# A change to a kernel

A Trainium2 kernel in Tile. Each change is traced through the code before it is run; then its result is given, and at the end why.

## The inputs

From the reference program:

~~~python
D_MODEL = 1024
BATCH = 1
SEQ = 1024
DEPTH = 1
CHUNK = 64
D_MIX = D_MODEL
EPS = 1e-6
GM_WIDTH = D_MIX // 4
GM_HEADS = 4
GM_HEAD_DIM = GM_WIDTH // GM_HEADS
GM_BLOCK = 128
CV_WIDTH = D_MIX // 4
CV_KERNEL = 31
DN_WIDTH = D_MIX // 2
DN_HEAD_DIM = 128
DN_HEADS = DN_WIDTH // DN_HEAD_DIM
DN_CONV = 4
D_FF = -(-8 * D_MODEL // (3 * 256)) * 256
SPLIT_SIZES = (GM_WIDTH, GM_WIDTH, CV_WIDTH, CV_WIDTH,
               DN_WIDTH, DN_WIDTH, DN_WIDTH, DN_WIDTH, DN_HEADS, DN_HEADS)
D_PROJ = 2 * GM_WIDTH + 2 * CV_WIDTH + 4 * DN_WIDTH + 2 * DN_HEADS
kernel_name = "hybrid_gmlp_conv_deltanet_block"
_first_inputs = setup_inputs
_narrow_inputs = setup_inputs
~~~

The reference program's inputs, by name, type and shape:

~~~text
x: float32 [1, 1024, 1024]
mix_norm_g: float32 [1, 1024]
w_in: float32 [1, 1024, 3080]
gm_ln_g: float32 [1, 256]
gm_ln_b: float32 [1, 256]
gm_ws: float32 [1, 4, 128, 128]
gm_bs: float32 [1, 4, 128]
cv_dw_w: float32 [1, 31, 256]
cv_dw_b: float32 [1, 256]
cv_ln_g: float32 [1, 256]
cv_ln_b: float32 [1, 256]
dn_conv_w: float32 [1, 4, 1536]
dn_a_log: float32 [1, 4]
dn_dt_bias: float32 [1, 4]
dn_norm_g: float32 [1, 128]
w_out: float32 [1, 1024, 1024]
ffn_norm_g: float32 [1, 1024]
w_gate: float32 [1, 1024, 2816]
w_up: float32 [1, 1024, 2816]
w_down: float32 [1, 2816, 1024]
final_norm_g: float32 [1024]
~~~

## The kernel

This version passes the check below. Parts that the changes do not touch are left out, as marked.

~~~python
from contextlib import ExitStack
import concourse.bass as bass
import concourse.tile as tile
from concourse import mybir
from concourse.masks import make_identity, make_upper_triangular
from concourse._compat import with_exitstack
F32 = mybir.dt.float32
F32R = mybir.dt.float32r
BF16 = mybir.dt.bfloat16
AF = mybir.ActivationFunctionType
ALU = mybir.AluOpType
PSUM = bass.MemoryType.PSUM
DRAM = bass.MemoryType.DRAM
P = 128
T = 1024
D = 1024
H = 512
KT = 8
NC = 8
NH = 4
EPS = 1e-6
NEG = -1e30
FT = 22
GROUPS = [4, 4, 4, 4, 4, 2]
V_MIXG, V_FFNG, V_FING = 0, 8, 16
V_DWB, V_LNG, V_LNB, V_NG, V_BS = 24, 26, 28, 30, 31
V_CONV, V_DW = 35, 83
V_ALL = 145
@with_exitstack
def tile_kernel(ctx: ExitStack, tc: tile.TileContext, xT, xtok, wt, wub, wv, wout, wg, wu, wd, wdl,
                vecs, rows, wsT, out):
    nc = tc.nc
    PE, ACT, DVE, POOL = nc.tensor, nc.scalar, nc.vector, nc.gpsimd
    const = ctx.enter_context(tc.tile_pool(name="const", bufs=1))
# ... lines 35 to 41 stand in the diff
    paux = ctx.enter_context(tc.tile_pool(name="paux", bufs=4, space=PSUM))
    def dt(name, dtype=F32):
        return dp.tile([P, H], dtype, tag="d", name=name)
    def d3(name, dtype=F32):
        return dp.tile([P, NH, P], dtype, tag="d", name=name)
    def c4(name, shape):
        return c4p.tile(shape, F32, tag="c4", name=name)
    def mm_ps(name):
        return pmm.tile([P, H], F32, tag="mm", name=name)
    def aux3(name):
        return paux.tile([P, NH, P], F32, tag="aux", name=name)
    def aux(name):
        return paux.tile([P, H], F32, tag="aux", name=name)
    def f32(ap):
        return ap.bitcast(F32)
    def split(src, name):
        hi, lo = dt(f"{name}_h", F32R), dt(f"{name}_l", F32R)
        ACT.copy(hi, src)
        DVE.tensor_tensor(lo, src, f32(hi), op=ALU.subtract)
        return hi, lo
    vec = const.tile([P, V_ALL], F32, name="vec")
    nc.sync.dma_start(vec, vecs)
    ident = const.tile([P, P], F32, name="ident")
    make_identity(nc, ident)
    identb = const.tile([P, P], BF16, name="identb")
    DVE.tensor_copy(identb, ident)
    tri = const.tile([P, P], F32, name="tri")
    make_upper_triangular(nc, tri, val=1.0, diag=True)
    maskneg = const.tile([P, P], BF16, name="maskneg")
    mtmp = const.tile([P, P], F32, name="mtmp")
    POOL.memset(mtmp, 0.0)
    POOL.affine_select(out=mtmp, in_=mtmp, compare_op=ALU.is_ge, fill=NEG, base=0,
                       pattern=[[1, P]], channel_multiplier=-1)
    DVE.tensor_copy(maskneg, mtmp)
    ones = const.tile([P, P], F32, name="ones")
# ... lines 77 to 90 stand in the diff
            ACT.activation(hi, s, AF.Copy, scale=vec[:, V_MIXG + kt:V_MIXG + kt + 1])
# ... lines 92 to 136 stand in the diff
            for a, b in ((hi, xh), (hi, xl), (lo, xh)):
                for hf in range(2):
                    PE.matmul(ps[hf], lhsT=a[:, kt * P:(kt + 1) * P], rhs=b[kt][hf],
                              start=(kt == 0 and a is hi and b is xh), stop=(kt == KT - 1 and a is lo))
# ... lines 141 to 147 stand in the diff
        w = lambda m: vec[:, V_CONV + 4 * ct + m:V_CONV + 4 * ct + m + 1]
        DVE.tensor_scalar(acc, pre[:, 1:1 + T], w(0), None, op0=ALU.mult)
# ... lines 150 to 175 stand in the diff
    for c in range(NC):
        hf, i = divmod(c, NH)
        ps = mm_ps(f"pu{c}")
        for kt in range(KT):
            hi, lo = wparts[kt // 3]
            o = (kt % 3) * 264
            for a, b in ((xh, hi), (xl, hi), (xh, lo)):
                PE.matmul(ps[:, 0:264], lhsT=a[kt][hf][:, i * P:(i + 1) * P], rhs=b[:, o:o + 264],
# ... lines 184 to 238 stand in the diff
    DVE.scalar_tensor_tensor(az, z, -1.0, z, op0=ALU.mult, op1=ALU.max)
    e = const.tile([P, NC, NH], F32, name="e")
    ACT.activation(e, az, AF.Exp, scale=-1.0)
    s1 = const.tile([P, NC, NH], F32, name="s1")
    DVE.tensor_scalar(s1, e, 2.0, None, op0=ALU.add)
    DVE.reciprocal(s1, s1)
    DVE.tensor_tensor(s1, s1, e, op=ALU.mult)
    s2 = const.tile([P, NC, NH], F32, name="s2")
    DVE.tensor_tensor(s2, s1, s1, op=ALU.mult)
    pl = const.tile([P, NC, NH], F32, name="pl")
    DVE.tensor_scalar(pl, s2, 1.0 / 19, None, op0=ALU.mult)
    for m in (17, 15, 13, 11, 9, 7, 5, 3):
        DVE.scalar_tensor_tensor(pl, pl, 1.0 / m, s2, op0=ALU.add, op1=ALU.mult)
    DVE.scalar_tensor_tensor(pl, pl, 1.0, s1, op0=ALU.add, op1=ALU.mult)
    DVE.tensor_scalar(z, z, 0.0, None, op0=ALU.max)
    DVE.scalar_tensor_tensor(pl, pl, 2.0, z, op0=ALU.mult, op1=ALU.add)
    ea = const.tile([P, NH], F32, name="ea")
    ACT.activation(ea, rowb[:, 512:516], AF.Exp)
    la = const.tile([P, NC, NH], F32, name="la")
    DVE.scalar_tensor_tensor(la, pl, -1.0, ea[:, None, :].to_broadcast([P, NC, NH]), op0=ALU.mult, op1=ALU.mult)
    beta = const.tile([P, NC, NH], F32, name="beta")
# ... lines 260 to 272 stand in the diff
    ngam = const.tile([P, NC, NH], F32, name="ngam")
    DVE.tensor_scalar(ngam, gps[:, 0], -1.0, None, op0=ALU.mult)
    ekd = const.tile([P, NC, NH], F32, name="ekd")
    DVE.tensor_tensor(ekd, gps[:, 1], ngam, op=ALU.add)
    ACT.activation(ekd, ekd, AF.Exp)
    egl = const.tile([P, NC, NH], F32, name="egl")
    ACT.activation(egl, gps[:, 1], AF.Exp)
# ... lines 280 to 287 stand in the diff
        hf, i = divmod(c, NH)
        cs = slice(i * P, (i + 1) * P)
        pa = aux3(f"grow{c}")
        for h in range(NH):
            PE.matmul(pa[:, h], lhsT=la[:, c, h:h + 1].to_broadcast([P, P]), rhs=tri, start=(h == 0), stop=False,
                      skip_group_check=True)
        eg = d3(f"eg{c}")
        ACT.activation(eg, pa, AF.Exp)
        PE.matmul(pa, lhsT=identb, rhs=maskneg[:, None, :].to_broadcast([P, NH, P]), start=False, stop=True,
                  skip_group_check=True)
        DT = d3(f"DT{c}")
        for h in range(NH):
            ACT.activation(DT[:, h], pa[:, h], AF.Exp, bias=ngam[:, c, h:h + 1])
        pk = aux3(f"kk{c}")
        for h in range(NH):
            PE.matmul(pk[:, h], lhsT=kh[hf][:, h, cs], rhs=kh[hf][:, h, cs], start=True, stop=True)
        lt = d3(f"lt{c}")
        for h in range(NH):
            DVE.scalar_tensor_tensor(lt[:, h], pk[:, h], bk[:, c, h:h + 1], DT[:, h], op0=ALU.mult, op1=ALU.mult)
        nc.sync.dma_start(LTd[c], lt)
        for b in range(4):
            bs = slice(b * 32, (b + 1) * 32)
            p0 = c * 16 + b * 4
            nc.sync.dma_start(blk[p0:p0 + 4], LTd[c, bs, :, bs].rearrange("j h i -> h j i"))
        pq = aux3(f"qk{c}")
        for h in range(NH):
            PE.matmul(pq[:, h], lhsT=kh[hf][:, h, cs], rhs=qh[hf][:, h, cs], start=True, stop=True)
        DVE.tensor_tensor(DT, pq, DT, op=ALU.mult)
        nc.sync.dma_start(QKd[c], DT)
        POOL.tensor_tensor(qh[hf][:, :, cs], qh[hf][:, :, cs], eg, op=ALU.mult)
# ... lines 318 to 333 stand in the diff
        ACT.activation(acc, acc, AF.Silu)
        for hf in range(2):
            pt = aux3(f"vt{h}{hf}")
            for i in range(NH):
                c = hf * NH + i
# ... lines 339 to 401 stand in the diff
        if c < NC - 1:
            pS = aux3(f"S{c}")
            for h in range(NH):
                PE.matmul(pS[:, h], lhsT=kd[:, h], rhs=u[:, h], start=True, stop=True)
            S = d3(f"Sn{c}")
            if c == 0:
                DVE.tensor_copy(S, pS)
            else:
                for h in range(NH):
                    DVE.scalar_tensor_tensor(S[:, h], So[:, h], egl[:, c, h:h + 1], pS[:, h],
                                             op0=ALU.mult, op1=ALU.add)
        po = aux3(f"o{c}")
        for h in range(NH):
# ... lines 415 to 431 stand in the diff
        g = c4(f"cg{j}", [P, T])
        for hf in range(2):
            hs = slice(hf * H, (hf + 1) * H)
            DVE.tensor_tensor(g[:, hs], pg[hf], rbc[:, hs], op=ALU.mult)
        ACT.activation(g, g, AF.Sigmoid)
        POOL.tensor_tensor(g, g, rbc, op=ALU.mult)
        pa = proj(load_w(wt[j], f"wca{j}"), f"pca{j}")
        y = c4(f"cy{j}", [P, T + 30])
        POOL.memset(y[:, 0:30], 0.0)
# ... lines 441 to 452 stand in the diff
    for c in range(NC):
        hf, i = divmod(c, NH)
        ps = aux(f"cvt{c}")
        for j in range(2):
            PE.transpose(ps[:, j * P:(j + 1) * P], ycv[j][:, c * P:(c + 1) * P], ident)
        ACT.copy(ytk[hf][:, i], ps[:, 0:256])
        st = sp.tile([P, 6], F32, name="st")
        DVE.bn_stats(st, ytk[hf][:, i])
        DVE.bn_aggr(mvc[:, c], st)
    rstd_of(cr, mvc, "c")
    for c in range(NC):
# ... lines 464 to 471 stand in the diff
            y = dt(f"ybt{j}{hf}")
# ... lines 473 to 486 stand in the diff
        mix = []
        for kt in range(4):
            t = dt(f"yab{kt}{hf}")
# ... lines 490 to 501 stand in the diff
            if n % 4 == 0:
                x1[hf][n // 4] = kqp.tile([P, NH, H], F32, tag="kq", name=f"x1{hf}{n}")
            hi, lo = load_w(wout[n], f"wo{hf}{n}")
            xr = dt(f"xr{hf}{n}")
            nc.sync.dma_start(xr, xT[n, :, hf * H:(hf + 1) * H])
            ps = mm_ps(f"po{hf}{n}")
            for kt in range(KT):
                mh, ml = mix[kt]
                for a, b in ((hi, mh), (hi, ml), (lo, mh)):
                    PE.matmul(ps, lhsT=a[:, kt * P:(kt + 1) * P], rhs=b,
                              start=(kt == 0 and a is hi and b is mh), stop=(kt == KT - 1 and a is lo))
            dst = x1[hf][n // 4][:, n % 4]
            DVE.tensor_tensor(dst, ps, xr, op=ALU.add)
            if n == 0:
                ACT.activation(acc, dst, AF.Square)
            else:
                ACT.activation(xr, dst, AF.Square)
                POOL.tensor_tensor(acc, acc, xr, op=ALU.add)
        ps = aux(f"ssx{hf}")
        PE.matmul(ps, lhsT=ones, rhs=acc, start=True, stop=True)
        ACT.activation(acc, ps, AF.Sqrt, bias=epsc, scale=1.0 / D)
        DVE.reciprocal(acc, acc)
        for n in range(KT):
            t = dt(f"h2{hf}{n}")
            DVE.scalar_tensor_tensor(t, x1[hf][n // 4][:, n % 4], vec[:, V_FFNG + n:V_FFNG + n + 1], acc,
                                     op0=ALU.mult, op1=ALU.mult)
            h2[n][hf] = split(t, f"h2s{hf}{n}")
    def gate_up(f, hf, wgt, wut):
        pss = []
        for hi, lo in (wgt, wut):
            ps = mm_ps(f"ff{f}{hf}")
            for kt in range(KT):
                mh, ml = h2[kt][hf]
                for a, b in ((hi, mh), (hi, ml), (lo, mh)):
# ... lines 536 to 545 stand in the diff
        ff = {}
        for fp in range(f0, f0 + gn):
            ws = (load_w(wg[fp], f"wg{fp}"), load_w(wu[fp], f"wu{fp}"))
            for hf in range(2):
                ff[fp, hf] = gate_up(fp, hf, *ws)
        if not last:
            for n2 in range(4):
                hi, lo = load_w(wd[gi, n2], f"wd{gi}{n2}")
                for n in (2 * n2, 2 * n2 + 1):
                    for hf in range(2):
                        ps = mm_ps(f"pd{gi}{n}{hf}")
                        for k in range(gn):
                            o = ((n % 2) * gn + k) * P
                            fh, fl = ff[f0 + k, hf]
                            for a, b in ((hi, fh), (hi, fl), (lo, fh)):
                                PE.matmul(ps, lhsT=a[:, o:o + P], rhs=b, start=(k == 0 and a is hi and b is fh),
                                          stop=(k == gn - 1 and a is lo))
                        dst = x1[hf][n // 4][:, n % 4]
                        DVE.tensor_tensor(dst, ps, dst, op=ALU.add)
        else:
            wl = [load_w(wdl[i], f"wdl{i}") for i in range(2)]
            for hf in range(2):
                acc = dt(f"sqf{hf}")
                for n in range(KT):
                    hi, lo = wl[n // 4]
                    ps = mm_ps(f"pd{gi}{n}{hf}")
                    for k in range(gn):
                        o = ((n % 4) * gn + k) * P
                        fh, fl = ff[f0 + k, hf]
                        for a, b in ((hi, fh), (hi, fl), (lo, fh)):
                            PE.matmul(ps, lhsT=a[:, o:o + P], rhs=b, start=(k == 0 and a is hi and b is fh),
                                      stop=(k == gn - 1 and a is lo))
                    dst = x1[hf][n // 4][:, n % 4]
                    DVE.tensor_tensor(dst, ps, dst, op=ALU.add)
                    if n == 0:
                        ACT.activation(acc, dst, AF.Square)
                    else:
                        t = dt(f"sqt{hf}{n}")
                        ACT.activation(t, dst, AF.Square)
                        POOL.tensor_tensor(acc, acc, t, op=ALU.add)
                ps = aux(f"ssf{hf}")
                PE.matmul(ps, lhsT=ones, rhs=acc, start=True, stop=True)
                ACT.activation(acc, ps, AF.Sqrt, bias=epsc, scale=1.0 / D)
                DVE.reciprocal(acc, acc)
                for n in range(KT):
                    t = dt(f"out{hf}{n}")
                    DVE.scalar_tensor_tensor(t, x1[hf][n // 4][:, n % 4], vec[:, V_FING + n:V_FING + n + 1], acc,
                                             op0=ALU.mult, op1=ALU.mult)
                    nc.sync.dma_start(out[n * P:(n + 1) * P, hf * H:(hf + 1) * H], t)
        f0 += gn
def _layout(np, i):
    def c(a):
        return np.ascontiguousarray(a)
    def tiles(w):
        k, n = w.shape
        return c(w.reshape(k // P, P, n // P, P).transpose(2, 1, 0, 3)).reshape(n // P, P, k)
    def col(a):
        return c(a.reshape(-1, P).T)
    x = i["x"][0]
    w = i["w_in"][0]
    ub = np.concatenate([w[:, 0:256], w[:, 3072:3080]], axis=1).reshape(KT, P, 264).transpose(1, 0, 2)
    wub = np.zeros((3, P, 1024), np.float32)
    for g, (a, b) in enumerate(((0, 3), (3, 6), (6, 8))):
        wub[g, :, 0:(b - a) * 264] = ub[:, a:b].reshape(P, -1)
    wv = c(w[:, 256:512].reshape(2, 4, P, 256).transpose(0, 2, 1, 3)).reshape(2, P, 1024)
    d = i["w_down"][0]
    d5 = d[0:20 * P].reshape(5, 4, P, 4, 2, P)
    wd = c(d5.transpose(0, 3, 2, 4, 1, 5)).reshape(5, 4, P, 1024)
    dl = d[20 * P:].reshape(2, P, 2, 4, P)
    wdl = c(dl.transpose(2, 1, 3, 0, 4)).reshape(2, P, 1024)
    conv = i["dn_conv_w"][0].reshape(4, 12, P).transpose(2, 1, 0).reshape(P, 48)
    dw = i["cv_dw_w"][0].reshape(31, 2, P).transpose(2, 1, 0).reshape(P, 62)
    vecs = np.concatenate([col(i["mix_norm_g"][0]), col(i["ffn_norm_g"][0]), col(i["final_norm_g"]),
                           col(i["cv_dw_b"][0]), col(i["cv_ln_g"][0]), col(i["cv_ln_b"][0]),
                           col(i["dn_norm_g"][0]), c(i["gm_bs"][0].T), conv, dw], axis=1)
    rows = np.concatenate([i["gm_ln_g"][0], i["gm_ln_b"][0], i["dn_a_log"][0], i["dn_dt_bias"][0]])[None]
    return {
        "xT": c(x.T).reshape(KT, P, T), "xtok": c(x).reshape(NC, P, D),
        "wt": tiles(w[:, 512:3072]), "wub": wub, "wv": wv, "wout": tiles(i["w_out"][0]),
        "wg": tiles(i["w_gate"][0]), "wu": tiles(i["w_up"][0]), "wd": wd, "wdl": wdl,
        "vecs": c(vecs), "rows": c(rows), "wsT": c(i["gm_ws"][0].transpose(2, 0, 1)),
    }
def kernel(**inputs):
# ... lines 629 to 635 left out
    for name, a in _layout(_np, {k: _np.asarray(v) for k, v in inputs.items()}).items():
        arrays[f"in_{name}_dram"] = a
        args.append(nc.dram_tensor(f"in_{name}_dram", a.shape, _mybir.dt.from_np(a.dtype), kind="ExternalInput").ap())
    args.append(nc.dram_tensor("out_0_dram", (D, T), F32, kind="ExternalOutput").ap())
# ... lines 640 to 642 left out
    return _np.ascontiguousarray(r.results[0]["out_0_dram"].T).reshape(1, T, D)
~~~

## The check

Each version is built for the chip and then run in the instruction-level simulator with its race detector on. The run must end, and the outputs must be finite and agree with the reference within bounds. A version can fail by a data race, a semaphore race, a deadlock, NaN or inf, wrong values, a read of memory that it has not written, or a refusal by the build. The simulator fills memory that was never written with NaN and refuses most reads of bytes that still belong to an earlier tile. Tile gives a tile its slot at its first write; tiles of one tag take their slots in the order in which the code first writes them, while other ready work may be reordered; a deadlock over slots is found when the kernel is built. The race detector takes semaphore waits and drains, with what follows from them, as order. Queue order serves between TensorE's matmuls and transposes, except in the row-tile case below; on another engine it does not order a compute instruction's write after an earlier compute instruction's read, whatever the distance. It also counts as data races, when nothing orders them, two engines on one PSUM bank and 32-partition quadrant, reads included; two matmuls from different row tiles of one tiling mode into one bank and quadrant; and two Pool instructions in which different Q7 cores both read or both write the same 16 partitions, the cores being counted from each operand's start partition. A wait on an engine's compute instruction covers its earlier compute instructions. Most reads of SBUF or PSUM bytes last written under another tensor's name are refused, padding included.

## Change 1, to the kernel above

~~~diff
--- before.py
+++ after.py
@@ -35,7 +35,7 @@
     wp = ctx.enter_context(tc.tile_pool(name="wp", bufs=3))
     kqp = ctx.enter_context(tc.tile_pool(name="kqp", bufs=4))
     c4p = ctx.enter_context(tc.tile_pool(name="c4p", bufs=6))
-    dp = ctx.enter_context(tc.tile_pool(name="dp", bufs=50))
+    dp = ctx.enter_context(tc.tile_pool(name="dp", bufs=48))
     sp = ctx.enter_context(tc.tile_pool(name="sp", bufs=2))
     dram = ctx.enter_context(tc.tile_pool(name="dram", bufs=1, space=DRAM))
     pmm = ctx.enter_context(tc.tile_pool(name="pmm", bufs=4, space=PSUM))
@@ -77,14 +77,34 @@
     DVE.memset(ones, 1.0)
     epsc = const.tile([P, 1], F32, name="epsc")
     DVE.memset(epsc, EPS)
-    maskA = const.tile([P, P], F32, name="maskA")
-    DVE.memset(maskA, 0.0)
-    DVE.memset(maskA[0:32, 32:64], 1.0)
-    DVE.memset(maskA[64:96, 96:128], 1.0)
     xh, xl = [[None, None] for _ in range(KT)], [[None, None] for _ in range(KT)]
+    def split_w(hi, lo, raw):
+        ACT.copy(hi, raw)
+        DVE.tensor_tensor(lo, raw, f32(hi), op=ALU.subtract)
+    def w_tiles(name):
+        return (wp.tile([P, 1024], F32R, tag="hi", name=f"{name}_h"),
+                wp.tile([P, 1024], F32R, tag="lo", name=f"{name}_l"))
+    def load_w(src, name, n=1024):
+        raw = wp.tile([P, 1024], F32, tag="raw", name=f"{name}_r", bufs=2)
+        hi, lo = w_tiles(name)
+        nc.sync.dma_start(raw[:, 0:n], src)
+        split_w(hi[:, 0:n], lo[:, 0:n], raw[:, 0:n])
+        return hi, lo
+    NS = 3
+    w0 = [w_tiles(f"wk{h}") for h in range(NS)]
+    w0r = [c4(f"wkr{h}", [P, 1024]) for h in range(NS)]
+    ps0 = [[(mm_ps if h < 2 else aux)(f"pk{h}{hf}") for hf in range(2)] for h in range(NS)]
     for kt in range(KT):
+        if kt % 2 == 0:
+            for h in range(NS):
+                ws = slice(kt * P, (kt + 2) * P)
+                nc.sync.dma_start(w0r[h][:, ws], wt[8 + h, :, ws])
         raw = c4(f"xraw{kt}", [P, T])
         nc.sync.dma_start(raw, xT[kt])
+        if kt % 2 == 0:
+            for h in range(NS):
+                ws = slice(kt * P, (kt + 2) * P)
+                split_w(w0[h][0][:, ws], w0[h][1][:, ws], w0r[h][:, ws])
         for hf in range(2):
             hi, lo = dt(f"xh{kt}{hf}", F32R), dt(f"xl{kt}{hf}", F32R)
             s = raw[:, hf * H:(hf + 1) * H]
@@ -92,45 +112,41 @@
             DVE.scalar_tensor_tensor(lo, s, vec[:, V_MIXG + kt:V_MIXG + kt + 1], f32(hi),
                                      op0=ALU.mult, op1=ALU.subtract)
             xh[kt][hf], xl[kt][hf] = hi, lo
-    def load_w(src, name, n=1024):
-        raw = wp.tile([P, 1024], F32, tag="raw", name=f"{name}_r", bufs=2)
-        hi = wp.tile([P, 1024], F32R, tag="hi", name=f"{name}_h")
-        lo = wp.tile([P, 1024], F32R, tag="lo", name=f"{name}_l")
-        nc.sync.dma_start(raw[:, 0:n], src)
-        ACT.copy(hi[:, 0:n], raw[:, 0:n])
-        DVE.tensor_tensor(lo[:, 0:n], raw[:, 0:n], f32(hi[:, 0:n]), op=ALU.subtract)
-        return hi, lo
+        for h in range(NS):
+            hi, lo = w0[h]
+            for a, b in ((hi, xh), (hi, xl), (lo, xh)):
+                for hf in range(2):
+                    PE.matmul(ps0[h][hf], lhsT=a[:, kt * P:(kt + 1) * P], rhs=b[kt][hf],
+                              start=(kt == 0 and a is hi and b is xh), stop=(kt == KT - 1 and a is lo))
     rowb = const.tile([P, 520], F32, name="rowb")
     wsm = const.tile([P, NH, P], F32, name="wsm")
     r = const.tile([P, NC], F32, name="r")
     rbc = const.tile([P, T], F32, name="rbc")
-    def token_scale():
-        row1 = const.tile([1, 520], F32, name="row1")
-        nc.sync.dma_start(row1, rows)
-        POOL.partition_broadcast(rowb, row1, channels=P)
-        nc.sync.dma_start(wsm, wsT)
-        for h in range(NH):
-            POOL.affine_select(out=wsm[:, h], in_=wsm[:, h], compare_op=ALU.is_ge, fill=0.0, base=0,
-                               pattern=[[1, P]], channel_multiplier=-1)
-        ss = const.tile([P, NC], F32, name="ss")
-        for c in range(NC):
-            xt = c4(f"xtok{c}", [P, T])
-            nc.sync.dma_start(xt, xtok[c])
-            if c % 2:
-                ACT.activation(xt, xt, AF.Square, accum_out=ss[:, c:c + 1])
-            else:
-                DVE.scalar_tensor_tensor(xt, xt, 1.0, xt, op0=ALU.mult, op1=ALU.mult,
-                                         accum_out=ss[:, c:c + 1])
-        rt = const.tile([P, NC], F32, name="rt")
-        ACT.activation(rt, ss, AF.Sqrt, bias=epsc, scale=1.0 / D)
-        DVE.reciprocal(r, rt)
-        for hf in range(2):
-            ps = aux3(f"rb{hf}")
-            for i in range(NH):
-                c = hf * NH + i
-                PE.matmul(ps[:, i], lhsT=r[:, c:c + 1].to_broadcast([P, P]), rhs=ident, start=True, stop=True)
-            DVE.tensor_copy(rbc[:, hf * H:(hf + 1) * H], ps.rearrange("p a b -> p (a b)"))
-    def proj(wtile, name, xs=None):
+    row1 = const.tile([1, 520], F32, name="row1")
+    ss = const.tile([P, NC], F32, name="ss")
+    for c in range(NC):
+        xt = c4(f"xtok{c}", [P, T])
+        nc.sync.dma_start(xt, xtok[c])
+        if c % 2:
+            ACT.activation(xt, xt, AF.Square, accum_out=ss[:, c:c + 1])
+        else:
+            DVE.scalar_tensor_tensor(xt, xt, 1.0, xt, op0=ALU.mult, op1=ALU.mult, accum_out=ss[:, c:c + 1])
+    rt = const.tile([P, NC], F32, name="rt")
+    ACT.activation(rt, ss, AF.Sqrt, bias=epsc, scale=1.0 / D)
+    DVE.reciprocal(r, rt)
+    for hf in range(2):
+        ps = aux3(f"rb{hf}")
+        for i in range(NH):
+            c = hf * NH + i
+            PE.matmul(ps[:, i], lhsT=r[:, c:c + 1].to_broadcast([P, P]), rhs=ident, start=True, stop=True)
+        DVE.tensor_copy(rbc[:, hf * H:(hf + 1) * H], ps.rearrange("p a b -> p (a b)"))
+    nc.sync.dma_start(row1, rows)
+    POOL.partition_broadcast(rowb, row1, channels=P)
+    nc.sync.dma_start(wsm, wsT)
+    for h in range(NH):
+        POOL.affine_select(out=wsm[:, h], in_=wsm[:, h], compare_op=ALU.is_ge, fill=0.0, base=0,
+                           pattern=[[1, P]], channel_multiplier=-1)
+    def proj(wtile, name):
         hi, lo = wtile
         ps = [mm_ps(f"{name}_{hf}") for hf in range(2)]
         for kt in range(KT):
@@ -141,7 +157,7 @@
         return ps
     def conv4(ps, ct, name):
         pre = c4(f"pre{name}", [P, T + 4])
-        DVE.memset(pre[:, 0:4], 0.0)
+        POOL.memset(pre[:, 0:4], 0.0)
         for hf in range(2):
             DVE.tensor_tensor(pre[:, 4 + hf * H:4 + (hf + 1) * H], ps[hf], rbc[:, hf * H:(hf + 1) * H], op=ALU.mult)
         acc = c4(f"acc{name}", [P, T])
@@ -150,26 +166,24 @@
         for m in range(1, 4):
             DVE.scalar_tensor_tensor(acc, pre[:, 1 + m:1 + m + T], w(m), acc, op0=ALU.mult, op1=ALU.add)
         return acc
+    kh = [kqp.tile([P, NH, H], F32, tag="kq", name=f"k{i}") for i in range(2)]
     qh = [kqp.tile([P, NH, H], F32, tag="kq", name=f"q{i}") for i in range(2)]
-    kh = [kqp.tile([P, NH, H], F32, tag="kq", name=f"k{i}") for i in range(2)]
     sums = const.tile([P, 2, NC, NH], F32, name="sums")
-    def qk_head(h, which):
+    def qk_head(ps, h, which):
         dst = (qh, kh)[which]
-        ps = proj(load_w(wt[4 + 4 * which + h], f"w{which}{h}"), f"p{which}{h}")
-        if which == 0 and h == 0:
-            token_scale()
         acc = conv4(ps, 4 * which + h, f"{which}{h}")
-        pss = paux.tile([P, NC], F32, tag="aux", name=f"pss{which}{h}")
         for hf in range(2):
             ACT.activation(dst[hf][:, h], acc[:, hf * H:(hf + 1) * H], AF.Silu)
-            sq = dt(f"sq{which}{h}{hf}")
-            ACT.activation(sq, dst[hf][:, h], AF.Square)
+            pt = aux3(f"sqt{which}{h}{hf}")
             for i in range(NH):
-                c = hf * NH + i
-                PE.matmul(pss[:, c:c + 1], lhsT=sq[:, i * P:(i + 1) * P], rhs=ones[:, 0:1], start=True, stop=True)
-        DVE.tensor_scalar(sums[:, which, :, h], pss, EPS, None, op0=ALU.add)
-    for h in range(NH):
-        qk_head(h, 0)
+                PE.transpose(pt[:, i], dst[hf][:, h, i * P:(i + 1) * P], ident)
+            for i in range(NH):
+                junk = sp.tile([P, P], BF16, name="junk")
+                ACT.activation(junk, pt[:, i], AF.Square, accum_out=sums[:, which, hf * NH + i, h:h + 1])
+    for h in range(NS):
+        qk_head(ps0[h], h, 1)
+    for h in range(NS, NH):
+        qk_head(proj(load_w(wt[8 + h], f"wk{h}"), f"pk{h}"), h, 1)
     ba = const.tile([P, NC, 8], F32, name="ba")
     ug = [c4(f"ug{i}", [P, NH, 256]) for i in range(2)]
     wparts = [load_w(wub[i, :, 0:n * 264], f"wub{i}", n * 264) for i, n in enumerate((3, 3, 2))]
@@ -184,55 +198,6 @@
                           start=(kt == 0 and a is xh and b is hi), stop=(kt == KT - 1 and b is lo))
         ACT.activation(ug[hf][:, i], ps[:, 0:256], AF.Gelu, scale=r[:, c:c + 1])
         DVE.tensor_scalar(ba[:, c], ps[:, 256:264], r[:, c:c + 1], None, op0=ALU.mult)
-    wparts = [load_w(wv[i], f"wv{i}") for i in range(2)]
-    vg = [c4(f"vg{i}", [P, NH, 256]) for i in range(2)]
-    mv = const.tile([P, NC, 2], F32, name="mv")
-    for c in range(NC):
-        hf, i = divmod(c, NH)
-        ps = mm_ps(f"pv{c}")
-        for kt in range(KT):
-            hi, lo = wparts[kt // 4]
-            o = (kt % 4) * 256
-            for a, b in ((xh, hi), (xl, hi), (xh, lo)):
-                PE.matmul(ps[:, 0:256], lhsT=a[kt][hf][:, i * P:(i + 1) * P], rhs=b[:, o:o + 256],
-                          start=(kt == 0 and a is xh and b is hi), stop=(kt == KT - 1 and b is lo))
-        ACT.activation(vg[hf][:, i], ps[:, 0:256], AF.Gelu, scale=r[:, c:c + 1])
-        st = sp.tile([P, 6], F32, name="st")
-        DVE.bn_stats(st, vg[hf][:, i])
-        DVE.bn_aggr(mv[:, c], st)
-    def rstd_of(dst, mvt, name):
-        t = const.tile([P, NC], F32, name=f"sd{name}")
-        ACT.activation(t, mvt[:, :, 1], AF.Sqrt, bias=epsc)
-        DVE.reciprocal(dst, t)
-    gr = const.tile([P, NC], F32, name="gr")
-    rstd_of(gr, mv, "g")
-    for c in range(NC):
-        hf, i = divmod(c, NH)
-        DVE.tensor_scalar(vg[hf][:, i], vg[hf][:, i], mv[:, c, 0:1], gr[:, c:c + 1],
-                          op0=ALU.subtract, op1=ALU.mult)
-    for hf in range(2):
-        POOL.tensor_tensor(vg[hf], vg[hf], rowb[:, None, 0:256].to_broadcast([P, NH, 256]), op=ALU.mult)
-        POOL.tensor_tensor(vg[hf], vg[hf], rowb[:, None, 256:512].to_broadcast([P, NH, 256]), op=ALU.add)
-    for h in range(NH):
-        cs = slice(h * 64, (h + 1) * 64)
-        ps = aux(f"sp{h}").rearrange("p (n d) -> p n d", d=64)
-        for hf in range(2):
-            PE.matmul(ps[:, hf * NH:(hf + 1) * NH], lhsT=wsm[:, h], rhs=vg[hf][:, :, cs], start=True, stop=True)
-        for hf in range(2):
-            DVE.scalar_tensor_tensor(ug[hf][:, :, cs], ps[:, hf * NH:(hf + 1) * NH],
-                                     vec[:, V_BS + h:V_BS + h + 1], ug[hf][:, :, cs],
-                                     op0=ALU.add, op1=ALU.mult)
-    yab = dram.tile([4, 2, P, H], F32, name="yab")
-    for kt in range(2):
-        for hf in range(2):
-            ps = aux3(f"ya{kt}{hf}")
-            for i in range(NH):
-                PE.transpose(ps[:, i], ug[hf][:, i, kt * P:(kt + 1) * P], ident)
-            y = dt(f"yat{kt}{hf}")
-            ACT.copy(y, ps.rearrange("p a b -> p (a b)"))
-            nc.sync.dma_start(yab[kt, hf], y)
-    for h in range(NH):
-        qk_head(h, 1)
     z = const.tile([P, NC, NH], F32, name="z")
     DVE.tensor_tensor(z, ba[:, :, 4:8], rowb[:, None, 516:520].to_broadcast([P, NC, NH]), op=ALU.add)
     az = const.tile([P, NC, NH], F32, name="az")
@@ -260,13 +225,13 @@
     ACT.activation(beta, ba[:, :, 0:4], AF.Exp, scale=-1.0)
     DVE.tensor_scalar(beta, beta, 1.0, None, op0=ALU.add)
     DVE.reciprocal(beta, beta)
+    ssk = const.tile([P, NC, NH], F32, name="ssk")
+    DVE.tensor_scalar(ssk, sums[:, 1], EPS, None, op0=ALU.add)
     bk = const.tile([P, NC, NH], F32, name="bk")
-    DVE.reciprocal(bk, sums[:, 1])
+    DVE.reciprocal(bk, ssk)
     DVE.tensor_tensor(bk, bk, beta, op=ALU.mult)
     sk = const.tile([P, NC, NH], F32, name="sk")
-    ACT.activation(sk, sums[:, 1], AF.Sqrt)
-    qadd = const.tile([P, NC, NH], F32, name="qadd")
-    DVE.tensor_scalar(qadd, sums[:, 0], EPS * P, None, op0=ALU.mult)
+    ACT.activation(sk, ssk, AF.Sqrt)
     gps = paux.tile([P, 2, NC, NH], F32, tag="aux", name="gps")
     PE.matmul(gps[:, 0], lhsT=tri, rhs=la, start=True, stop=True)
     PE.matmul(gps[:, 1], lhsT=ones, rhs=la, start=True, stop=True)
@@ -280,8 +245,13 @@
     neg = const.tile([P, NC, NH], F32, name="neg")
     ACT.activation(neg, gps[:, 0], AF.Exp)
     DVE.tensor_scalar(neg, neg, -1.0, None, op0=ALU.mult)
+    for h in range(NH):
+        qk_head(proj(load_w(wt[4 + h], f"wq{h}"), f"pq{h}"), h, 0)
+    qadd = const.tile([P, NC, NH], F32, name="qadd")
+    DVE.tensor_scalar(qadd, sums[:, 0], EPS, EPS * P, op0=ALU.add, op1=ALU.mult)
     LTd = dram.tile([NC, P, NH, P], F32, name="LTd")
     QKd = dram.tile([NC, P, NH, P], F32, name="QKd")
+    VSd = dram.tile([NC, P, NH, P], F32, name="VSd")
     Md = dram.tile([P, 32, 32], F32, name="Md")
     blk = c4("blk", [P, 32, 32])
     for c in range(NC):
@@ -318,16 +288,15 @@
     mb = c4("mb", [P, 32, 32])
     POOL.memset(mb, 0.0)
     POOL.memset(mb.rearrange("p a b -> p (a b)")[:, 0:1024:33], 1.0)
-    mt = c4("mt", [P, 32, 32])
+    mt = const.tile([P, 256], F32, name="mt")
     for j in range(31):
         n = 31 - j
         w = j + 1
-        tmp = mt.rearrange("p a b -> p (a b)")[:, 0:n * w].rearrange("p (a b) -> p a b", b=w)
+        tmp = mt[:, 0:n * w].rearrange("p (a b) -> p a b", b=w)
         DVE.tensor_tensor(tmp, blk[:, j, j + 1:32].unsqueeze(2).to_broadcast([P, n, w]),
                           mb[:, j:j + 1, 0:w].to_broadcast([P, n, w]), op=ALU.mult)
         DVE.tensor_tensor(mb[:, j + 1:32, 0:w], mb[:, j + 1:32, 0:w], tmp, op=ALU.subtract)
     nc.sync.dma_start(Md, mb)
-    vs = [[None, None] for _ in range(NH)]
     for h in range(NH):
         ps = proj(load_w(wt[12 + h], f"wv_{h}"), f"pv_{h}")
         acc = conv4(ps, 8 + h, f"v{h}")
@@ -339,63 +308,84 @@
                 PE.transpose(pt[:, i], acc[:, c * P:(c + 1) * P], ident)
             t = d3(f"vs{h}{hf}")
             DVE.tensor_tensor(t, pt, sk[:, hf * NH:(hf + 1) * NH, h:h + 1].to_broadcast([P, NH, P]), op=ALU.mult)
-            vs[h][hf] = t
-    on = []
-    S = None
-    for c in range(NC):
+            nc.sync.dma_start(VSd[hf * NH:(hf + 1) * NH, :, h].rearrange("c p v -> p c v"), t)
+    Wb = [const.tile([P, NH, 64], F32, name=f"Wb{i}") for i in range(2)]
+    for i in range(2):
+        POOL.memset(Wb[i], 0.0)
+    def prep(c):
         hf, i = divmod(c, NH)
         cs = slice(i * P, (i + 1) * P)
-        M, MT, lt, qk = d3(f"M{c}"), d3(f"MT{c}"), d3(f"ltr{c}"), d3(f"qkr{c}")
+        M, MT, lt = d3(f"M{c}"), d3(f"MT{c}"), d3(f"ltr{c}")
         POOL.memset(M, 0.0)
         nc.sync.dma_start(lt, LTd[c])
-        nc.sync.dma_start(qk, QKd[c])
         for b in range(4):
             bs = slice(b * 32, (b + 1) * 32)
             p0 = c * 16 + b * 4
             nc.sync.dma_start(M[bs, :, bs], Md[p0:p0 + 4].rearrange("h i j -> i h j"))
+        qk, vs = d3(f"qkr{c}"), d3(f"vsr{c}")
+        nc.sync.dma_start(vs, VSd[c])
+        nc.sync.dma_start(qk, QKd[c])
         DVE.transpose(MT.rearrange("p a b -> p (a b)"), M.rearrange("p a b -> p (a b)"))
-        lta = d3(f"lta{c}")
-        POOL.tensor_tensor(lta, lt, maskA[:, None, :].to_broadcast([P, NH, P]), op=ALU.mult)
+        q4 = lambda t: t.rearrange("p h (a b c) -> p h a b c", a=2, b=2)
+        MTs = q4(MT)[:, :, :, 1]
+        W = Wb[c % 2]
         pw = aux3(f"pw{c}")
         for h in range(NH):
-            PE.matmul(pw[:, h], lhsT=lta[:, h], rhs=M[:, h], start=True, stop=True)
-        W = d3(f"W{c}")
-        ACT.copy(W, pw)
+            for b in range(2):
+                j0 = b * 64
+                PE.matmul(pw[0:32, h, b * 32:b * 32 + 32], lhsT=lt[j0:j0 + 32, h, j0 + 32:j0 + 64],
+                          rhs=M[j0:j0 + 32, h, j0:j0 + 32], start=True, stop=True)
+        ACT.copy(W[32:64, :, 0:32], pw[0:32, :, 0:32])
+        ACT.copy(W[96:128, :, 32:64], pw[0:32, :, 32:64])
         pm = aux3(f"pm{c}")
         for h in range(NH):
-            PE.matmul(pm[:, h], lhsT=MT[:, h], rhs=W[:, h], start=True, stop=True)
-        DVE.tensor_tensor(M, M, pm, op=ALU.subtract)
+            PE.matmul(pm[0:32, h, 0:32], lhsT=MT[32:64, h, 32:64], rhs=W[32:64, h, 0:32], start=True, stop=True)
+        DVE.tensor_scalar(M[32:64, :, 0:32], pm[0:32, :, 0:32], -1.0, None, op0=ALU.mult)
         pm = aux3(f"pmt{c}")
         for h in range(NH):
-            PE.matmul(pm[:, h], lhsT=W[:, h], rhs=MT[:, h], start=True, stop=True)
-        DVE.tensor_tensor(MT, MT, pm, op=ALU.subtract)
+            PE.matmul(pm[0:64, h, 0:64], lhsT=W[:, h], rhs=MTs[:, h], start=True, stop=True)
+        DVE.tensor_scalar(MT[0:32, :, 32:64], pm[0:32, :, 0:32], -1.0, None, op0=ALU.mult)
+        DVE.tensor_scalar(MT[64:96, :, 96:128], pm[32:64, :, 32:64], -1.0, None, op0=ALU.mult)
         pw = aux3(f"pw2{c}")
         for h in range(NH):
-            PE.matmul(pw[:, h, 0:64], lhsT=lt[0:64, h], rhs=M[0:64, h, 0:64], start=True, stop=True)
-        ACT.copy(W[64:128, :, 0:64], pw[64:128, :, 0:64])
+            PE.matmul(pw[0:64, h, 0:64], lhsT=lt[0:64, h, 64:128], rhs=M[0:64, h, 0:64], start=True, stop=True)
+        W2 = sp.tile([P, NH, 64], F32, name="W2")
+        ACT.copy(W2[64:128], pw[0:64, :, 0:64])
         pm = aux3(f"pm2{c}")
         for h in range(NH):
-            PE.matmul(pm[0:64, h, 0:64], lhsT=W[64:128, h, 0:64], rhs=MT[64:128, h, 64:128], start=True, stop=True)
-        ACT.activation(MT[0:64, :, 64:128], pm[0:64, :, 0:64], AF.Copy, scale=-1.0)
+            PE.matmul(pm[0:64, h, 0:64], lhsT=W2[64:128, h], rhs=MT[64:128, h, 64:128], start=True, stop=True)
+        DVE.tensor_scalar(MT[0:64, :, 64:128], pm[0:64, :, 0:64], -1.0, None, op0=ALU.mult)
         pk = aux3(f"kt{c}")
         for h in range(NH):
             PE.transpose(pk[:, h], kh[hf][:, h, cs], ident)
         kd = d3(f"kd{c}")
         DVE.tensor_tensor(kd, pk, ekd[:, c].unsqueeze(2).to_broadcast([P, NH, P]), op=ALU.mult)
-        if c == 0:
-            rhs = [vs[h][hf][:, i] for h in range(NH)]
-        else:
+        return MT, qk, vs, kd
+    OTd = dram.tile([NH, 2, P, H], F32, name="OTd")
+    so = const.tile([P, NC, NH], F32, name="so")
+    rr = const.tile([P, NC, NH], F32, name="rr")
+    on = []
+    S = None
+    ready = prep(0)
+    for c in range(NC):
+        hf, i = divmod(c, NH)
+        cs = slice(i * P, (i + 1) * P)
+        MT, qk, vs, kd = ready
+        if c < NC - 1:
+            ready = prep(c + 1)
+        if c > 0:
             pk = aux3(f"ks{c}")
             rt = d3(f"rt{c}")
             for h in range(NH):
                 PE.matmul(pk[:, h], lhsT=kh[hf][:, h, cs], rhs=S[:, h], start=True, stop=True)
             for h in range(NH):
-                DVE.scalar_tensor_tensor(rt[:, h], pk[:, h], neg[:, c, h:h + 1], vs[h][hf][:, i],
+                DVE.scalar_tensor_tensor(rt[:, h], pk[:, h], neg[:, c, h:h + 1], vs[:, h],
                                          op0=ALU.mult, op1=ALU.add)
-            rhs = [rt[:, h] for h in range(NH)]
+        else:
+            rt = vs
         pu = aux3(f"u{c}")
         for h in range(NH):
-            PE.matmul(pu[:, h], lhsT=MT[:, h], rhs=rhs[h], start=True, stop=True)
+            PE.matmul(pu[:, h], lhsT=MT[:, h], rhs=rt[:, h], start=True, stop=True)
         u = d3(f"u{c}")
         DVE.tensor_tensor(u, pu, bk[:, c].unsqueeze(2).to_broadcast([P, NH, P]), op=ALU.mult)
         So = S
@@ -415,17 +405,73 @@
             if c > 0:
                 PE.matmul(po[:, h], lhsT=qh[hf][:, h, cs], rhs=So[:, h], start=True, stop=False)
             PE.matmul(po[:, h], lhsT=qk[:, h], rhs=u[:, h], start=(c == 0), stop=True)
-        so = sp.tile([P, NH], F32, name="so")
-        junk = d3(f"junk{c}")
-        for h in range(NH):
-            ACT.activation(junk[:, h], po[:, h], AF.Square, accum_out=so[:, h:h + 1])
-        rr = sp.tile([P, NH], F32, name="rr")
-        DVE.scalar_tensor_tensor(rr, so, 1.0 / P, qadd[:, c], op0=ALU.mult, op1=ALU.add)
-        ACT.activation(rr, rr, AF.Sqrt)
-        DVE.reciprocal(rr, rr)
         o = d3(f"on{c}")
-        DVE.tensor_tensor(o, po, rr.unsqueeze(2).to_broadcast([P, NH, P]), op=ALU.mult)
+        ACT.copy(o, po)
+        for h in range(NH):
+            junk = sp.tile([P, P], BF16, name="junk")
+            ACT.activation(junk, o[:, h], AF.Square, accum_out=so[:, c, h:h + 1])
         on.append(o)
+        if i == NH - 1:
+            cc = slice(hf * NH, (hf + 1) * NH)
+            DVE.scalar_tensor_tensor(rr[:, cc], so[:, cc], 1.0 / P, qadd[:, cc], op0=ALU.mult, op1=ALU.add)
+            ACT.activation(rr[:, cc], rr[:, cc], AF.Sqrt)
+            DVE.reciprocal(rr[:, cc], rr[:, cc])
+            for c2 in range(hf * NH, (hf + 1) * NH):
+                POOL.tensor_tensor(on[c2], on[c2], rr[:, c2].unsqueeze(2).to_broadcast([P, NH, P]), op=ALU.mult)
+            for h in range(NH):
+                ps = aux3(f"yc{h}{hf}")
+                for i2 in range(NH):
+                    PE.transpose(ps[:, i2], on[hf * NH + i2][:, h], ident)
+                t = dt(f"yct{h}{hf}")
+                ACT.activation(t, ps.rearrange("p a b -> p (a b)"), AF.Copy, scale=vec[:, V_NG:V_NG + 1])
+                nc.sync.dma_start(OTd[h, hf], t)
+    yab = dram.tile([4, 2, P, H], F32, name="yab")
+    def rstd_of(dst, mvt, name):
+        t = const.tile([P, NC], F32, name=f"sd{name}")
+        ACT.activation(t, mvt[:, :, 1], AF.Sqrt, bias=epsc)
+        DVE.reciprocal(dst, t)
+    wparts = [load_w(wv[i], f"wv{i}") for i in range(2)]
+    vg = [c4(f"vg{i}", [P, NH, 256]) for i in range(2)]
+    mv = const.tile([P, NC, 2], F32, name="mv")
+    for c in range(NC):
+        hf, i = divmod(c, NH)
+        ps = mm_ps(f"pv{c}")
+        for kt in range(KT):
+            hi, lo = wparts[kt // 4]
+            o = (kt % 4) * 256
+            for a, b in ((xh, hi), (xl, hi), (xh, lo)):
+                PE.matmul(ps[:, 0:256], lhsT=a[kt][hf][:, i * P:(i + 1) * P], rhs=b[:, o:o + 256],
+                          start=(kt == 0 and a is xh and b is hi), stop=(kt == KT - 1 and b is lo))
+        ACT.activation(vg[hf][:, i], ps[:, 0:256], AF.Gelu, scale=r[:, c:c + 1])
+        st = sp.tile([P, 6], F32, name="st")
+        DVE.bn_stats(st, vg[hf][:, i])
+        DVE.bn_aggr(mv[:, c], st)
+    gr = const.tile([P, NC], F32, name="gr")
+    rstd_of(gr, mv, "g")
+    for c in range(NC):
+        hf, i = divmod(c, NH)
+        DVE.tensor_scalar(vg[hf][:, i], vg[hf][:, i], mv[:, c, 0:1], gr[:, c:c + 1],
+                          op0=ALU.subtract, op1=ALU.mult)
+    for hf in range(2):
+        POOL.tensor_tensor(vg[hf], vg[hf], rowb[:, None, 0:256].to_broadcast([P, NH, 256]), op=ALU.mult)
+        POOL.tensor_tensor(vg[hf], vg[hf], rowb[:, None, 256:512].to_broadcast([P, NH, 256]), op=ALU.add)
+    for h in range(NH):
+        cs = slice(h * 64, (h + 1) * 64)
+        ps = aux(f"sp{h}").rearrange("p (n d) -> p n d", d=64)
+        for hf in range(2):
+            PE.matmul(ps[:, hf * NH:(hf + 1) * NH], lhsT=wsm[:, h], rhs=vg[hf][:, :, cs], start=True, stop=True)
+        for hf in range(2):
+            DVE.scalar_tensor_tensor(ug[hf][:, :, cs], ps[:, hf * NH:(hf + 1) * NH],
+                                     vec[:, V_BS + h:V_BS + h + 1], ug[hf][:, :, cs],
+                                     op0=ALU.add, op1=ALU.mult)
+    for kt in range(2):
+        for hf in range(2):
+            ps = aux3(f"ya{kt}{hf}")
+            for i in range(NH):
+                PE.transpose(ps[:, i], ug[hf][:, i, kt * P:(kt + 1) * P], ident)
+            y = dt(f"yat{kt}{hf}")
+            ACT.copy(y, ps.rearrange("p a b -> p (a b)"))
+            nc.sync.dma_start(yab[kt, hf], y)
     ycv = []
     for j in range(2):
         pg = proj(load_w(wt[2 + j], f"wcg{j}"), f"pcg{j}")
@@ -441,12 +487,23 @@
         for hf in range(2):
             hs = slice(hf * H, (hf + 1) * H)
             DVE.tensor_tensor(y[:, 30 + hf * H:30 + (hf + 1) * H], pa[hf], g[:, hs], op=ALU.mult)
+        ycv.append(y)
+    SGd = dram.tile([NH, 2, P, H], F32, name="SGd")
+    for h in range(NH):
+        ps = proj(load_w(wt[16 + h], f"wg_{h}"), f"pg_{h}")
+        for hf in range(2):
+            t = dt(f"sg{h}{hf}")
+            DVE.tensor_tensor(t, ps[hf], rbc[:, hf * H:(hf + 1) * H], op=ALU.mult)
+            ACT.activation(t, t, AF.Silu)
+            nc.sync.dma_start(SGd[h, hf], t)
+    for j in range(2):
+        y = ycv[j]
         acc = c4(f"ca{j}", [P, T])
         w = lambda m: vec[:, V_DW + 31 * j + m:V_DW + 31 * j + m + 1]
         DVE.tensor_scalar(acc, y[:, 0:T], w(0), vec[:, V_DWB + j:V_DWB + j + 1], op0=ALU.mult, op1=ALU.add)
         for m in range(1, 31):
             DVE.scalar_tensor_tensor(acc, y[:, m:m + T], w(m), acc, op0=ALU.mult, op1=ALU.add)
-        ycv.append(acc)
+        ycv[j] = acc
     mvc = const.tile([P, NC, 2], F32, name="mvc")
     cr = const.tile([P, NC], F32, name="cr")
     ytk = [c4(f"ytk{i}", [P, NH, 256]) for i in range(2)]
@@ -464,8 +521,8 @@
         hf, i = divmod(c, NH)
         DVE.tensor_scalar(ytk[hf][:, i], ytk[hf][:, i], mvc[:, c, 0:1], cr[:, c:c + 1],
                           op0=ALU.subtract, op1=ALU.mult)
-    for j in range(2):
-        for hf in range(2):
+    for hf in range(2):
+        for j in range(2):
             ps = aux3(f"cvb{j}{hf}")
             for i in range(NH):
                 PE.transpose(ps[:, i], ytk[hf][:, i, j * P:(j + 1) * P], ident)
@@ -473,14 +530,6 @@
             ACT.activation(y, ps.rearrange("p a b -> p (a b)"), AF.Silu,
                            scale=vec[:, V_LNG + j:V_LNG + j + 1], bias=vec[:, V_LNB + j:V_LNB + j + 1])
             nc.sync.dma_start(yab[2 + j, hf], y)
-    sg = [[None, None] for _ in range(NH)]
-    for h in range(NH):
-        ps = proj(load_w(wt[16 + h], f"wg_{h}"), f"pg_{h}")
-        for hf in range(2):
-            t = dt(f"sg{h}{hf}")
-            DVE.tensor_tensor(t, ps[hf], rbc[:, hf * H:(hf + 1) * H], op=ALU.mult)
-            ACT.activation(t, t, AF.Silu)
-            sg[h][hf] = t
     x1 = [[None, None], [None, None]]
     h2 = [[None, None] for _ in range(KT)]
     for hf in range(2):
@@ -490,12 +539,10 @@
             nc.sync.dma_start(t, yab[kt, hf])
             mix.append(split(t, f"mab{kt}{hf}"))
         for h in range(NH):
-            ps = aux3(f"yc{h}{hf}")
-            for i in range(NH):
-                PE.transpose(ps[:, i], on[hf * NH + i][:, h], ident)
-            t = dt(f"yct{h}{hf}")
-            DVE.scalar_tensor_tensor(t, ps.rearrange("p a b -> p (a b)"), vec[:, V_NG:V_NG + 1], sg[h][hf],
-                                     op0=ALU.mult, op1=ALU.mult)
+            t, g = dt(f"otr{h}{hf}"), dt(f"sgr{h}{hf}")
+            nc.sync.dma_start(t, OTd[h, hf])
+            nc.sync.dma_start(g, SGd[h, hf])
+            DVE.tensor_tensor(t, t, g, op=ALU.mult)
             mix.append(split(t, f"myc{h}{hf}"))
         acc = dt(f"sqa{hf}")
         for n in range(KT):
@@ -536,10 +583,15 @@
                     PE.matmul(ps, lhsT=a[:, kt * P:(kt + 1) * P], rhs=b,
                               start=(kt == 0 and a is hi and b is mh), stop=(kt == KT - 1 and a is lo))
             pss.append(ps)
-        s = dt(f"fs{f}{hf}")
+        s = c4(f"fs{f}{hf}", [P, H])
         ACT.activation(s, pss[0], AF.Silu)
         DVE.tensor_tensor(s, s, pss[1], op=ALU.mult)
-        return split(s, f"ff{f}{hf}")
+        if f % 4 < 3:
+            return split(s, f"ff{f}{hf}")
+        hl = c4p.tile([P, 2, H], F32R, tag="c4", name=f"ffhl{f}{hf}")
+        ACT.copy(hl[:, 0], s)
+        DVE.tensor_tensor(hl[:, 1], s, f32(hl[:, 0]), op=ALU.subtract)
+        return hl[:, 0], hl[:, 1]
     f0 = 0
     for gi, gn in enumerate(GROUPS):
         last = gi == len(GROUPS) - 1
~~~

### Trace

1. Hunks in diff order.
- `dp` goes from 50 to 48 slots.
- `maskA` is removed. `load_w` moves up, and `split_w` and `w_tiles` are new, taken out of it. `w0` (wp hi/lo), `w0r` (c4) and `ps0` (four "mm", two "aux" banks) are new.
- Three k-head projections run inside the kt loop, and `token_scale` is inlined.
- The `pre` memset moves to POOL.
- `kh` comes before `qh`; `qk_head` uses transposes and Square with `accum_out` into `sums`.
- The v branch, spatial mix and `yab` move later.
- `ssk` is new, q heads move after `neg`, and `qadd` adds EPS itself.
- `VSd` is new, `mt` becomes const [P,256], and `vs` goes through DRAM.
- `prep(c)` is new, with `Wb`, `W2` and block matmuls into `pw`, `pm`, `pmt`, `pw2`, `pm2`.
- `so` and `rr` become const, normalisation runs per half, and `OTd` is new.
- `SGd` is new, the conv loop is split, and the `cvb` loop order is swapped.
- `gate_up` takes `s` and `hl` from c4.

2. Opening loop, slots. c4 has 6 slots: `w0r` holds 3 until its kt=6 split, and `xraw` rotates in the other 3. `w0` fills the 3 hi and 3 lo slots, all released after the kt=7 matmuls, before `load_w(wt[11])`. At kt=0, `ws` = 0:256 feeds the matmuls of kt 0 and 1. At kt=6, 768:1024 feeds kt 6 and 7. Every column is split before it is read.

3. Do the held `ps0` banks starve `rbc`? `ps0[0]` and `ps0[1]` take all 4 "mm" slots, and `ps0[2]` takes 2 "aux". `rb0` and `rb1` take the other two and are freed by `DVE.tensor_copy(rbc...)`. `conv4(ps0[h])` needs only `rbc` and c4 slots, which are free after the `xtok` tiles. `sqt` tiles rotate in two free banks. No cycle forms.

4. `sums`. `pt[:, i]` holds tokens on partitions and head dims along the free axis, so `accum_out` gives the per-token square sum at [which, hf*4+i, h]. `sums[:, 1]` is complete before `ssk`, and `sums[:, 0]` before `qadd`. `qadd` = (sum+EPS)·EPS·P equals the old value, since EPS was previously added when `sums` was written.

5. `mt`. n+w = 32, so n·w is 31 at j=0, 256 at j=15 and 31 at j=30. The maximum equals the width of 256.

6. `VSd`. `t` is [p, chunk i, v], stored to `VSd[hf*4:(hf+1)*4, :, h]` as "p c v". Four heads and two halves cover all of it before `prep(0)` loads `VSd[0]`.

7. `pw` in `prep`. The lines are `PE.matmul(pw[0:32, h, b * 32:b * 32 + 32], lhsT=lt[j0:j0 + 32, h, j0 + 32:j0 + 64], rhs=M[j0:j0 + 32, h, j0:j0 + 32], ...)` with `j0 = b * 64`.
- c=0, h=0, b=0: operands on partitions 0:32, output on partitions 0:32, columns 0:32.
- h=0, b=1: operands on partitions 64:96, output on partitions 0:32, columns 32:64.
- h=1, b=0: partitions 0:32 again, columns 128:160. The pattern repeats up to h=3, b=1.

`pw` is [P,4,128] fp32, which is 2048 bytes, one bank, and all eight outputs lie in quadrant 0. The Trainium skill, "TensorE: Matmul & The Clock Gate", states that the row tile follows the start partition of `lhsT`/`rhs` and that matmuls on different row tiles run concurrently. Both matmuls have K=32 and M=32, so they share one tiling mode, at row tiles 0 and 64.

8. Does anything order b=0 against b=1? Both sit next to each other on the TensorE queue, and the check does not accept queue order across row tiles of one tiling mode in one bank and quadrant. No other engine's instruction stands between them in the code. Waits carried by b=1 are on its `lt` and `M` inputs, written by DMA and the POOL memset, and none follows from the b=0 matmul. The first readers, the two `ACT.copy(W[...], pw...)`, come after all eight matmuls. The Trainium skill, "PSUM — Partial Sum Buffer", states that two TensorE writes from different row tiles of one tiling mode into one bank and quadrant collide, and that software must synchronise them. The old `pw` matmul spanned all 128 rows and had no such pair. This matches the check's race on "two matmuls from different row tiles of one tiling mode into one bank and quadrant", first at c=0, h=0.

9. The other banks in `prep`. `pm{c}` uses only row tile 32, `pw2` only rows 0:64, `pm2` only rows 64:128, and `pmt` contracts over K=128. Each is its own live tile in its own bank, so no second pair exists inside a tile.

10. Values in `prep`. The old code subtracted MT·W over both blocks of `M`. The new code writes only `M[32:64, :, 0:32]`. After that, `M` is read only as `M[0:64, h, 0:64]`, so the block at [96:128, 64:96] is not needed.
- `W` is zeroed once; rows 32:64 × columns 0:32 and rows 96:128 × columns 32:64 are rewritten each chunk.
- `MTs` selects columns 32:64 and 96:128, giving a 64-wide `rhs`. Output [0:32, 0:32] contracts over rows 32:64, and [32:64, 32:64] over rows 96:128. These are negated into `MT[0:32, :, 32:64]` and `MT[64:96, :, 96:128]`, the transposes of the old updates.
- `W2[64:128]` is written before it is read over the same range.

The arithmetic is preserved.

11. `dp` count with 48 slots. `xh` and `xl` hold 32 until the gate projection. The `on` tiles hold up to 4 per half, released after the `yc` transposes. Counting at c=3 during `prep(4)`: 32 + `on0..2` (3) + current MT, qk, vs, kd (4) + S (1) + prep's M, lt, MT, qk, vs, kd (6) = 46. M and lt are released inside `prep`, leaving 44. Adding rt, u, Sn and o gives 48, with rt released before o is written. The count fits.

In the FFN, `h2` holds 32, and f%4<3 gives 3×2×2 = 12, total 44. `hl` uses c4 with two live tiles plus `s`.

12. c4 late. `blk` and `mb` are released after the `Md` store, and `ug` holds 2. During the v heads, `pre` and `acc` bring the count to at most 6. `vg` adds 2, and `ug`/`vg` are released after `yab`. The two `y`, the two `acc` and `ytk` reach at most 6.

13. Space. `dp` saves 4 KiB and `maskA` 0.5 KiB. The main additions are `mt` 1 KiB, `Wb` 2×1 KiB, `W2` 2×1 KiB and `junk` 2×256 B. Net growth is about 1 KiB, so no total is formed.

14. Later reads. `OTd[h, hf]` is written at c=3 and c=7, and `SGd` in the gate loop, both before the `mix` loads. The V_NG scale is per partition after the transpose, as before. `yab` and `rstd_of` are defined before first use.

15. Weighing. Slots, values and first writes close. A build refusal over space or over the two-level `MTs` pattern is possible, but no printed line shows one. The `pw` pair at row tiles 0 and 64 into one bank and quadrant occurs on every schedule at `prep(0)`. The forecast is a data race.

Verdict before the run: it fails with a data race (chance of passing: 13 in 100).

### Result

The version failed with a data race.

~~~text
PsumBankConflict: PSUM bank conflict (core 0): PE WRITE(pw0_2015) and the earlier PE WRITE(pw0_2015) both use PSUM bank 5, partitions 0-31, and nothing orders them: the earlier instruction is PE instruction #1188 and engine PE is only synchronized with PE instructions through #1130. PSUM collision: two Tensor Engine matmuls from different row tiles (stationary operands at SBUF partitions 0 and 64, tiling mode 32x32) write the same PSUM bank quadrant (partitions 0-31 and 0-31) without ordering. The PE array runs different row tiles of one tiling mode concurrently; on trn2 this is NRT error 1004 (PSUM_COLLISION) at 4 or more fp32 columns per matmul and silently wrong sums at 1-2 columns.
Prior Instruction I-2016 :  PE Matmult wait:S[Pool_49]>=36 out=[dt.float32@pw0_2015_set:[[512, 32], [1, 32]]] in=[dt.float32@M0_2001_set:[[512, 32], [1, 32]], dt.float32@ltr0_2003_set+32:[[512, 32], [1, 32]]] start_tensor_calc=True stop_tensor_calc=True tile_size=(32, 32) tile_position=(0, 0) 
Current Instruction I-2017 :  PE Matmult wait:S[DMAHW6_49]>=224 out=[dt.float32@pw0_2015_set+32:[[512, 32], [1, 32]]] in=[dt.float32@M0_2001_set+32832:[[512, 32], [1, 32]], dt.float32@ltr0_2003_set+32864:[[512, 32], [1, 32]]] start_tensor_calc=True stop_tensor_calc=True tile_size=(32, 32) tile_position=(64, 0) 
~~~

## Trying a fix

Steps 7 and 8 found it: I-2016 is h=0, b=0 at tile_position (0, 0), I-2017 is h=0, b=1 at (64, 0). Both write pw0_2015, bank 5, partitions 0-31, unordered. Giving each row tile its own PSUM tile is one cure; no other prep tile mixes row tiles.

~~~diff
--- before.py
+++ after.py
@@ -330,12 +330,12 @@
         MTs = q4(MT)[:, :, :, 1]
         W = Wb[c % 2]
-        pw = aux3(f"pw{c}")
+        pwb = [aux3(f"pwb{b}_{c}") for b in range(2)]
         for h in range(NH):
             for b in range(2):
                 j0 = b * 64
-                PE.matmul(pw[0:32, h, b * 32:b * 32 + 32], lhsT=lt[j0:j0 + 32, h, j0 + 32:j0 + 64],
+                PE.matmul(pwb[b][0:32, h, b * 32:b * 32 + 32], lhsT=lt[j0:j0 + 32, h, j0 + 32:j0 + 64],
                           rhs=M[j0:j0 + 32, h, j0:j0 + 32], start=True, stop=True)
-        ACT.copy(W[32:64, :, 0:32], pw[0:32, :, 0:32])
-        ACT.copy(W[96:128, :, 32:64], pw[0:32, :, 32:64])
+        ACT.copy(W[32:64, :, 0:32], pwb[0][0:32, :, 0:32])
+        ACT.copy(W[96:128, :, 32:64], pwb[1][0:32, :, 32:64])
         pm = aux3(f"pm{c}")
         for h in range(NH):
~~~

Row tile 0 and row tile 64 now write different live tiles, hence different banks, and each copy reads exactly the columns its four matmuls wrote. The values stay the same. PSUM stays at eight banks; prep holds two of the four aux slots until the two copies, which need no further aux slot, so no cycle forms. The remaining risk is a later fault that the first run never reached, in the DRAM round trips or the FFN tiles. Chance of passing: 85 in 100.

The patched version passed the check.

The pass confirms that a PSUM tile per row tile removes the race, and that the rest of the change then gives right values in the simulator; the patched version was not run on a chip. The patch cures the fault without a wait between the two row tiles. It gives up one more "aux" slot until the copies are done. Sending b=1 to partitions 32:64 of `pw` would part the quadrants but keep both row tiles in one bank.

## Why change 1 failed

Matmuls from different row tiles of one tiling mode must not write one PSUM bank and quadrant unordered. The rule is the check's own, and the Trainium skill, "PSUM — Partial Sum Buffer", states it too. Before the change the `pw` matmul took all 128 rows, a single row tile. On a chip the failing version risks error 1004, since its 32 columns per matmul are above the 4 from which that error is stated.

The trace in hindsight. Steps 7 and 8 decided it, and the first run bore them out. That run also settled step 15's doubt about a build refusal: the kernel built, with the `MTs` pattern, the space and the slot counts of steps 2, 3, 11 and 12. The race stopped it before step 10's values for the `Wb`/`MTs` form could be compared; the passing run of the patched version, which keeps that form, supports them. It also supports step 9, since no second pair was reported.

To carry over. When a full-width matmul is split into blocks whose operands start at different partitions, list each block's row tile and its PSUM bank and quadrant. Unless something orders them, two row tiles of one tiling mode writing one bank and quadrant can collide even at disjoint columns, and TensorE queue order does not separate them.
